# A change to a kernel

A Trainium2 kernel in Tile for eight cores. Each change is traced through the code before it is run; then its result is given, and at the end why.

## The inputs

From the reference program:

~~~python
D_MODEL = 1024
BATCH = 1
SEQ = 1024
DEPTH = 1
HEAD_DIM = 64
BLOCK_Q = 128
N_SB_HEADS = 4
DIL_PATTERNS = ((128, 1), (512, 4), (2048, 16))
N_DIL_GROUPS = len(DIL_PATTERNS)
N_DIL_HEADS = 4
N_FOX_HEADS = 4
N_DIFF_HEADS = 4
DIFF_QK_DIM = HEAD_DIM // 2
N_BRANCH = 4
BRANCH_WIDTH = 4 * HEAD_DIM
D_FF = 4 * D_MODEL
RMS_EPS = 1e-6
N_ALIBI = N_DIL_GROUPS * N_DIL_HEADS + N_DIFF_HEADS
SB_W = N_SB_HEADS * HEAD_DIM
DIL_W = N_DIL_GROUPS * N_DIL_HEADS * HEAD_DIM
FOX_W = N_FOX_HEADS * HEAD_DIM
DIFF_QK_W = N_DIFF_HEADS * 2 * DIFF_QK_DIM
DIFF_V_W = N_DIFF_HEADS * HEAD_DIM
GATE_W = N_BRANCH * D_MODEL
SPLIT_SIZES = (SB_W,) * 3 + (DIL_W,) * 3 + (FOX_W,) * 3 + (N_FOX_HEADS,) + (DIFF_QK_W, DIFF_QK_W, DIFF_V_W) + (GATE_W,)
D_IN = sum(SPLIT_SIZES)
SPLIT_OFFSETS = tuple(sum(SPLIT_SIZES[:i + 1]) for i in range(len(SPLIT_SIZES) - 1))
kernel_name = 'hybrid_gated_four_mixer_decoder'
_drawn_inputs = setup_float32
def setup_float32(seed: int = 0) -> dict:
    key = jax.random.key(0)
    ks = jax.random.split(key, 16)
    nrm = lambda k, shape, scale: jax.random.normal(k, shape, jnp.float32) * scale
    return {
        'x': nrm(ks[0], (BATCH, SEQ, D_MODEL), 1.0),
        'mix_norm_g': 1.0 + nrm(ks[1], (DEPTH, D_MODEL), 0.05),
        'w_in': nrm(ks[2], (DEPTH, D_MODEL, D_IN), D_MODEL ** -0.5),
        'b_forget': jax.random.uniform(ks[3], (DEPTH, N_FOX_HEADS), jnp.float32, 1.0, 4.0),
        'lambda_q1': nrm(ks[4], (DEPTH, DIFF_QK_DIM), 0.1),
        'lambda_k1': nrm(ks[5], (DEPTH, DIFF_QK_DIM), 0.1),
        'lambda_q2': nrm(ks[6], (DEPTH, DIFF_QK_DIM), 0.1),
        'lambda_k2': nrm(ks[7], (DEPTH, DIFF_QK_DIM), 0.1),
        'diff_norm_g': 1.0 + nrm(ks[8], (DEPTH, HEAD_DIM), 0.05),
        'w_branch': nrm(ks[9], (DEPTH, N_BRANCH, BRANCH_WIDTH, D_MODEL), BRANCH_WIDTH ** -0.5),
        'w_out': nrm(ks[10], (DEPTH, D_MODEL, D_MODEL), D_MODEL ** -0.5),
        'mlp_norm_g': 1.0 + nrm(ks[11], (DEPTH, D_MODEL), 0.05),
        'w_up': nrm(ks[12], (DEPTH, D_MODEL, D_FF), D_MODEL ** -0.5),
        'w_down': nrm(ks[13], (DEPTH, D_FF, D_MODEL), D_FF ** -0.5),
        'final_norm_g': 1.0 + nrm(ks[14], (D_MODEL,), 0.05),
    }
def setup_float32(seed=0):
    import zlib
    import numpy as np
    out = dict(_drawn_inputs(seed))
    spreads = {}
    factors = {'lambda_k1': 3.351, 'lambda_q2': 6.506, 'lambda_k2': 6.227, 'diff_norm_g': 2.957}
    for name, (base, spread) in spreads.items():
        noise = np.random.default_rng([zlib.crc32(name.encode()), seed]).standard_normal(out[name].shape)
        drawn = base * np.exp(spread * noise) if base else spread * noise
        out[name] = __import__('jax').numpy.asarray(drawn.astype(out[name].dtype))
    for name, factor in factors.items():
        out[name] = (out[name] * factor).astype(out[name].dtype)
    return out
def setup_inputs():
    return {k: jnp.asarray(v).astype(jnp.bfloat16) for k, v in setup_float32(0).items()}
~~~

## The kernel

This version passes the check below. Parts that the changes do not touch are left out, as marked.

~~~python
import numpy as np
import ml_dtypes
from concourse import mybir, bass
from concourse.replica_groups import get_dma_mask_from_physical, logical_to_physical_core_id
from concourse.libnrt import PhysicalAddress
AF = mybir.ActivationFunctionType
AL = mybir.AluOpType
AX = mybir.AxisListType
BF = mybir.dt.bfloat16
# ... lines 10 to 17 stand in the diff
def _masks():
    out = np.zeros((2, 128, len(MASKS), 128), np.float32)
    a = np.arange(128)
    row, col = a[:, None], a[None, :]
    for r in range(2):
        def put(n, v):
# ... lines 24 to 52 stand in the diff
        put("MONE", -np.ones((128, 128)))
    return _bf(out.reshape(2, 128, -1))
def _pieces(v):
    v = np.asarray(v, np.float64)
    hi = v.astype(ml_dtypes.bfloat16).astype(np.float64)
    mid = (v - hi).astype(ml_dtypes.bfloat16).astype(np.float64)
    lo = (v - hi - mid).astype(ml_dtypes.bfloat16).astype(np.float64)
    return [hi, mid, lo]
def _augs():
    q = np.zeros((8, 7, 6, 512))
    k = np.zeros((8, 7, 8, 512))
    i = np.arange(512)
    cls1 = np.concatenate([c + 2 * np.arange(256) for c in range(2)])
    cls2 = np.concatenate([c + 8 * np.arange(64) for c in range(8)])
# ... lines 67 to 91 left out
def kernel(tc, ins, outs):
    nc = tc.nc
    pe, act, dve, pool, sp = nc.tensor, nc.scalar, nc.vector, nc.gpsimd, nc.sync
    ET = mybir.EngineType
    GROUP = [list(range(8))]
    c_mask = nc.inline_tensor(_masks(), name="c_mask")
    c_id = nc.inline_tensor(_bf(np.eye(128)), name="c_id")
# ... lines 99 to 102 left out
    c_ab = nc.inline_tensor(np.array([[[-1.0, 0.0]], [[0.0, -1.0]]], np.float32), name="c_ab")
    w_in = ins["w_in"][0].rearrange("(k p) c -> p k c", p=128)
    DS = 32 ** -0.5
    with tc.sbuf_pool(name="cst", bufs=1) as cp, tc.sbuf_pool(name="main", bufs=1) as mp, \
            tc.psum_pool(name="ps", bufs=1) as pp:
        def bank(shape, dt=F32, name="T", tag="T"):
            return pp.tile(shape, dt, name=name, tag=tag, bufs={"T": 3, "O": 1, "gp": 2, "S": 2}[tag])
        def mt(shape, dt, name, off, bufs=1, tag=None):
            return mp.tile(shape, dt, name=name, tag=tag or name, bufs=bufs, offset=int(off * KB))
        xt = mt([128, 4, 1024], BF, "xt", 0)
        idt = cp.tile([128, 128], BF, name="idt")
        ident = idt[:]
# ... lines 115 to 121 stand in the diff
        act.dma_start(out=idt[:], in_=c_id[:, :])
        xv = ins["x"][0].rearrange("(j i r) d -> r j i d", r=2, i=128)
        for j in range(4):
            sp.dma_start(out=xt[:, j, :], in_=xv[bass.ds(pr, 1), j].rearrange("o i d -> (o i) d"))
        def wcol(dst, base):
            sp.dma_start(out=dst, in_=w_in[:, :, bass.ds(ph * 64 + base, 64)])
        for s, base in enumerate((512, 2304, 3584, 4356)):
            wcol(WV[:, :, s * 64:(s + 1) * 64], base)
        sp.dma_start(out=WV[:, :, 256:257], in_=w_in[:, :, bass.ds(ph + 3840, 1)])
        bases = (0, 3072, 256, 3328, 768, 3844, 1536, 4100, 1024, 1280, 1792, 2048, 2560, 2816)
        for s in (2, 3, 6, 7, 0, 1, 4, 5, 8, 9, 10, 11, 12, 13):
            wcol(W[:, :, s, :], bases[s])
        bfg = cp.tile([128, 1], BF, name="bfg")
        sp.dma_start(out=bfg[:], in_=ins["b_forget"][0:1, bass.ds(ph, 1)].broadcast_to([128, 1]))
        fc = cp.tile([128, 132], F32, name="fc")
        sp.dma_start(out=fc[:], in_=c_f[:, :])
# ... lines 138 to 146 stand in the diff
        sp.dma_start(out=KA[64:71].rearrange("p s c -> p (s c)"),
                     in_=c_ak[bass.ds(pid, 1)].rearrange("o p f -> (o p) f"))
        mk = cp.tile([128, len(MASKS), 128], BF, name="mk")
        def M(n, w=1):
            return mk[:, MI[n]:MI[n] + w, :].rearrange("p m c -> p (m c)")
        lamv = cp.tile([128, 4, 32], BF, name="lamv")
        for n, nm_ in enumerate(("lambda_q1", "lambda_k1", "lambda_q2", "lambda_k2")):
            sp.dma_start(out=lamv[:, n, :], in_=ins[nm_][0:1, :].broadcast_to([128, 32]))
        dg = cp.tile([128, 64], BF, name="dg")
        sp.dma_start(out=dg[:], in_=ins["diff_norm_g"][0:1, :].broadcast_to([128, 64]))
        g2T = cp.tile([128, 8], BF, name="g2T")
        sp.dma_start(out=g2T[:], in_=ins["mlp_norm_g"][0].rearrange("(k p) -> p k", p=128))
        xl = cp.tile([128, 1024], BF, name="xl")
        xlv = ins["x"][0].rearrange("(c i r) d -> c r i d", r=2, i=64)
        for p in range(2):
            sp.dma_start(out=xl[p * 64:(p + 1) * 64, :],
                         in_=xlv[bass.ds(pid, 1), p].rearrange("o i d -> (o i) d"))
        ar = act.partition_id()
# ... lines 165 to 168 left out
        def spin(n):
            for m in range(n):
                pe.matmul(bank([128, 512], name="spin", tag=("O", "gp")[m % 2])[:], lhsT=zero[:, 0:128], rhs=zero[:], start=True, stop=True)
# ... lines 172 to 182 left out
        hT = mt([128, 8, 512], BF, "hT", 34.25)
# ... lines 184 to 194 left out
        def scale(t):
# ... lines 196 to 236 left out
        def zstep(S):
            j0 = S % 4
# ... lines 239 to 246 left out
        act.activation(KA[0:64, 0, :], ps[64:128, :], AF.Copy)
        ps = proj(3, "S")
        dve.tensor_copy(KA[0:64, 2, :], ps[0:64, :])
        dve.tensor_copy(KA[0:64, 1, :], ps[64:128, :])
        moves = [(KA[0:64, 3:6, :], KA[0:64, 0:3, :]), (SBK[:, 1, :], SBK[:, 0, :]),
                 (Vt[:, 4:8], Vt[:, 0:4]), (fl[:, 4:8], fl[:, 0:4])]
        with tc.collective(replica_groups=GROUP, shared_outs=[m[0] for m in moves], sems=1, stream="pair") as cc:
            for arm in tc.SwitchCoreId([ET.Pool], n=512):
                peer = logical_to_physical_core_id(arm.logical ^ 1, arm.node_id_4)
                pa = PhysicalAddress.from_phys(peer, node_id=arm.node_id_4)
                mask = get_dma_mask_from_physical(int(arm) % 128, peer)
                for dst, src in moves:
                    cc.remote_dma(dst, src, remote_sem=cc.sems[0], pid=pa.pnc, routing_id=pa.rid, dma_engine_mask=mask)
            cc.wait_inc(cc.sems[0], 16 * len(moves), acquire=[m[0] for m in moves])
        ps = proj(0)
        act.activation(SBQ[:], ps[0:64, :], AF.Copy, scale=0.125)
# ... lines 263 to 269 stand in the diff
        dve.tensor_scalar(QA[32:64, 2, :], ps[96:128, :], DS, None, AL.mult)
        zstep(0)
        zstep(1)
        ps = proj(4)
        dve.tensor_scalar(QA[0:64, 4, :].rearrange("p (c m) -> p c m", c=2), perm(ps[0:64, :], 2), 0.125, None, AL.mult)
        dve.tensor_scalar(QA[0:64, 5, :].rearrange("p (c m) -> p c m", c=8), perm(ps[64:128, :], 8), 0.125, None, AL.mult)
# ... lines 276 to 278 left out
        pool.tensor_scalar(nbf[:], bfg[:], -1.0, None, AL.mult)
        fsp = cp.tile([128, 8], F32, name="fsp")
        act.activation(fsp[:], fl[:], AF.Softplus, scale=-1.0, bias=nbf[:])
        ps = proj(5)
        dve.tensor_copy(KA[0:64, 6, :].rearrange("p (c m) -> p c m", c=2), perm(ps[0:64, :], 2))
        dve.tensor_copy(KA[0:64, 7, :].rearrange("p (c m) -> p c m", c=8), perm(ps[64:128, :], 8))
# ... lines 285 to 318 left out
        wbr = mt([128, 2, 4, 1024], BF, "wbr", 142.75)
# ... lines 320 to 324 left out
        sp.dma_start(out=wo[:], in_=ins["w_out"][0].rearrange("(k p) d -> p k d", p=128))
        g3 = cp.tile([128, 1024], BF, name="g3")
        sp.dma_start(out=g3[:], in_=ins["final_norm_g"].rearrange("(o d) -> o d", o=1).broadcast_to([128, 1024]))
        wupv = ins["w_up"][0].rearrange("(k p) (f c) -> f p k c", p=128, c=512)
        wdnv = ins["w_down"][0].rearrange("(f q p) d -> f p q d", p=128, q=4)
        wup, wdn = [None] * 8, [None] * 8
        for f, off in ((5, 158.75), (6, 166.75), (0, 0), (1, 8), (2, 16), (3, 24), (4, 58.25)):
# ... lines 332 to 335 left out
        for j in range(1, 4):
            w = 512 - 128 * j
            pool.tensor_tensor(sp2[:, off2[j]:off2[j] + w], spt[:, j, 0:w], spt[:, 4 + j, 0:w], AL.add)
        lp = cp.tile([128, 2, 32], F32, name="lp")
        pool.tensor_tensor(lp[:], lamv[:, 0:4:2, :], lamv[:, 1:4:2, :], AL.mult)
        ls = cp.tile([128, 2], F32, name="ls")
        dve.tensor_reduce(ls[:], lp[:], AX.X, AL.add)
        le = cp.tile([128, 2], F32, name="le")
        act.activation(le[:], ls[:], AF.Exp)
        nlam = cp.tile([128, 1], F32, name="nlam")
        pool.tensor_tensor(nlam[:], le[:, 1:2], le[:, 0:1], AL.subtract)
        pool.tensor_scalar(nlam[:], nlam[:], -0.2, None, AL.add)
        dg8 = cp.tile([128, 64], F32, name="dg8")
        pool.tensor_scalar(dg8[:], dg[:], 0.8, None, AL.mult)
        nm = cp.tile([128, 6, 4], BF, name="nm")
        nmp = cp.tile([128, 3, 2, 2], BF, name="nmp")
# ... lines 352 to 358 stand in the diff
                pe.matmul(mr[0:1, j * 128:(j + 1) * 128], lhsT=nm[:, slot, j:j + 1], rhs=ident, start=True, stop=True)
            return mr
# ... lines 361 to 384 stand in the diff
        def smax_dil():
            for j in range(4):
                S = bank([128, 512], name="S", tag="S")
                f0 = 0 if j else 64
                view = S[:, 0:384].rearrange("p (o c) -> p o c", o=2)[:, :, f0:192]
                keys = KA[0:71, 2:6:3, :][:, :, max(0, 128 * j - 64):128 * j + 128]
# ... lines 391 to 410 stand in the diff
            act.activation(mrow[:], m0[0:1, :], AF.Copy)
            m1 = maxrow(4)
            dve.tensor_tensor(mrow[:].rearrange("o (m c) -> o m c", c=2), mrow[:].rearrange("o (m c) -> o m c", c=2),
                              m1[0:1, :].rearrange("o (c m) -> o m c", c=2), AL.min)
            m2 = maxrow(5)
            dve.tensor_tensor(mrow[:].rearrange("o (m c) -> o m c", c=8), mrow[:].rearrange("o (m c) -> o m c", c=8),
                              m2[0:1, :].rearrange("o (c m) -> o m c", c=8), AL.min)
            dve.tensor_copy(QA[64:65, 3, :], mrow[:])
            act.activation(QA[64:65, 4, :].rearrange("o (c m) -> o c m", c=2), perm(mrow[:], 2), AF.Copy)
            dve.tensor_copy(QA[64:65, 5, :].rearrange("o (c m) -> o c m", c=8), perm(mrow[:], 8))
        def newP():
            return mt([128, 512], BF, "PT", 97.75, bufs=5)
        def pv_dense(O, P, S, mix, n):
            j0 = S % 4
# ... lines 425 to 459 stand in the diff
                    pe.matmul(T[:, 0:w], lhsT=M(tri), rhs=spt[:, 4 * o2 + j0, 0:w], start=False, stop=j0 == 3 and o2 == 1)
                for j2 in range(j0 + 1, 4):
                    w2 = 512 - 128 * j2
                    pe.matmul(T[:, (j2 - j0) * 128:w], lhsT=M("MONE"), rhs=sp2[:, off2[j2]:off2[j2] + w2],
# ... lines 464 to 497 stand in the diff
                if s < 8:
                    j0 = s % 4
                    w = 192 if j0 < 3 else 128
                    pe.matmul(D[0:65, j0 * 128:j0 * 128 + w], lhsT=Vt[:, s, 1, 0:65], rhs=P[:, 0:w],
                              start=s == 0, stop=False, skip_group_check=True)
                    return
                b = s - 8
                c, mb = b // 2, b % 2
                w = 256 if mb == 0 else 128
                od1 = D[0:65, :].rearrange("v (m c) -> v c m", c=2)
                od2 = D[0:65, :].rearrange("v (m c) -> v c m", c=8)
                pe.matmul(od1[:, c, mb * 128:mb * 128 + w], lhsT=V12[:, 0, b, 0:65], rhs=P[:, 0:w],
# ... lines 510 to 518 stand in the diff
                    if k == 7:
                        act.activation(G[:, :, d, :], gp[:].rearrange("p (s i) -> p s i", s=8), AF.Tanh, scale=0.5)
                    if k % 2 == 1:
# ... lines 522 to 576 stand in the diff
            pool.tensor_tensor(dss[:], dss[:], mhalf[:, 0:4], AL.pow)
            yield
# ... lines 579 to 671 stand in the diff
        st = cp.tile([128, 8], F32, name="st")
        scr = mt([128, 1024], BF, "scr", 100.75)
        def resid(half):
            c = slice(half * 512, half * 512 + 512)
# ... lines 676 to 700 stand in the diff
            act.activation(scr[:, c], x1[:, c], AF.Square, accum_out=st[:, half:half + 1])
        dve.tensor_tensor(st[:, 2:3], st[:, 0:1], st[:, 1:2], AL.add)
        dve.tensor_scalar(st[:, 2:3], st[:, 2:3], 1.0 / 1024, 1e-6, AL.mult, AL.add)
# ... lines 704 to 718 stand in the diff
        for n, c in enumerate((slice(0, 512), slice(512, 768), slice(768, 1024))):
            for f in range(8):
                for q in range(4):
                    pe.matmul(dn[n][:], lhsT=aT[:, f, q, :], rhs=wdn[f][:, q, c],
                              start=f == 0 and q == 0, stop=f == 7 and q == 3)
            dve.scalar_tensor_tensor(x1[:, c], dn[n][:], st[:, 3:4], x1[:, c], AL.mult, AL.add)
            act.activation(scr[:, c], x1[:, c], AF.Square, accum_out=st[:, 4 + n:5 + n])
            dve.tensor_tensor(x1[:, c], x1[:, c], g3[:, c], AL.mult)
        dve.tensor_reduce(st[:, 7:8], st[:, 4:7], AX.X, AL.add)
        dve.tensor_scalar(st[:, 7:8], st[:, 7:8], 1.0 / 1024, 1e-6, AL.mult, AL.add)
        pool.tensor_tensor(st[:, 7:8], st[:, 7:8], mhalf[:, 0:1], AL.pow)
        parts = [slice(c * 256, c * 256 + 256) for c in range(4)]
        for n, c in enumerate(parts):
            if n % 2 == 0:
                dve.tensor_scalar(of[:, c], x1[:, c], st[:, 7:8], None, AL.mult)
# ... lines 734 to 737 left out
        with tc.collective(replica_groups=GROUP, shared_outs=[og[:]], sems=4) as cc:
            for arm in tc.SwitchCoreId([ET.Pool], n=512):
# ... lines 740 to 742 left out
                mask = get_dma_mask_from_physical(int(arm) % 128, root)
                for n, c in enumerate(parts):
                    cc.remote_dma(og[:, rank, c], of[:, c], remote_sem=cc.sems[n], pid=pa.pnc, routing_id=pa.rid,
                                  dma_engine_mask=mask)
                if rank == 0:
# ... lines 748 to 751 left out
                    for n, c in enumerate(parts):
                        cc.wait_inc(cc.sems[n], total, acquire=[og[:, :, c]])
# ... lines 754 to 758 left out
~~~

## The check

Each version is built for the chip and then run in the instruction-level simulator with its race detector on. The run must end, and the outputs must be finite and agree with the reference within bounds. A version can fail by a data race, a semaphore race, a deadlock, NaN or inf, wrong values, a read of memory that it has not written, or a refusal by the build. The simulator fills memory that was never written with NaN and refuses most reads of bytes that still belong to an earlier tile. Tile gives a tile its slot at its first write; tiles of one tag take their slots in the order in which the code first writes them, while other ready work may be reordered; a deadlock over slots is found when the kernel is built.

## Change 1, to the kernel above

~~~diff
--- before.py
+++ after.py
@@ -10,8 +10,9 @@
 F32 = mybir.dt.float32
 NEG = -1.0e30
 KB = 1024
-MASKS = ["SC0", "SC1", "TC0", "TC1", "ST0", "ST1", "SN0", "SN1", "D0S", "D0S_", "D0S__", "D0T", "D0T_", "D0T__",
-         "D1Sp", "D1Sd", "D1Td", "D1Tp", "D2S", "D2T", "UGE", "UOX", "UXO", "MONE"]
+MASKS = ["Z0", "Z1", "Z2", "SC0", "Z3", "Z4", "Z5", "SC1", "TC0", "TC1", "ST0", "ST1", "SN0", "SN1",
+         "D0S", "D0S_", "D0S__", "D0T", "D0T_", "D0T__", "D1Sp", "D1Sd", "D1Td", "D1Tp", "D2T", "D2S",
+         "UGE", "UOX", "UXO", "MONE"]
 MI = {n: i for i, n in enumerate(MASKS)}
 def _bf(a):
     return np.asarray(a, dtype=np.float32).astype(ml_dtypes.bfloat16)
@@ -24,29 +25,31 @@
             out[r, :, MI[n], :] = v
         def neg(ok):
             return np.where(ok, 0.0, NEG)
+        def cap(ok):
+            return np.where(ok, -NEG, 0.0)
         d0s, d0t = [], []
         for o in range(2):
             kr = r if o == 0 else 1 - r
             dS = 2 * (row - col) + r - kr
             dT = -2 * (row - col) + r - kr
             put(f"SC{o}", neg(dS >= 0))
-            put(f"TC{o}", neg(dT >= 0))
+            put(f"TC{o}", cap(dT >= 0))
             put(f"ST{o}", (dT > 0).astype(np.float32))
-            put(f"SN{o}", neg(dT > 0))
+            put(f"SN{o}", cap(dT > 0))
             kk = np.arange(-64, 128)[None, :]
             dd = 2 * (row - kk) + r - kr
             d0s.append(neg((dd >= 0) & (dd <= 128)))
             qq = np.arange(0, 192)[None, :]
             dd = 2 * (qq - row) + r - kr
-            d0t.append(neg((dd >= 0) & (dd <= 128)))
+            d0t.append(cap((dd >= 0) & (dd <= 128)))
         out[r, :, MI["D0S"]:MI["D0S"] + 3, :] = np.concatenate(d0s, 1).reshape(128, 3, 128)
         out[r, :, MI["D0T"]:MI["D0T"] + 3, :] = np.concatenate(d0t, 1).reshape(128, 3, 128)
         put("D1Sd", neg(row >= col))
         put("D1Sp", neg(col >= row))
-        put("D1Td", neg(col >= row))
-        put("D1Tp", neg(row >= col))
+        put("D1Td", cap(col >= row))
+        put("D1Tp", cap(row >= col))
         put("D2S", neg((row // 64 == col // 64) & (row >= col)))
-        put("D2T", neg((row // 64 == col // 64) & (col >= row)))
+        put("D2T", cap((row // 64 == col // 64) & (col >= row)))
         put("UGE", -(row >= col).astype(np.float32))
         put("UXO", -(2 * row + 1 - r >= 2 * col + r).astype(np.float32))
         put("UOX", -(2 * row + r >= 2 * col + 1 - r).astype(np.float32))
@@ -115,7 +118,8 @@
         gT = cp.tile([128, 8], BF, name="gT")
         W = mt([128, 8, 14, 64], BF, "W", 16)
         WV = mt([128, 8, 257], BF, "WV", 30)
-        WG = mt([128, 8, 1024], BF, "WG", 42.25)
+        WG = mt([128, 8, 768], BF, "WG", 42.25)
+        WG2 = mt([128, 8, 256], BF, "WG2", 54.25)
         pid = sp.partition_id()
         pr, ph = pid % 2, pid // 2
         act.dma_start(out=gT[:], in_=ins["mix_norm_g"][0].rearrange("(k p) -> p k", p=128))
@@ -138,9 +142,9 @@
         identf, upper = fc[:, 0:128], fc[0:4, 128:132]
         ab = cp.tile([4, 2], F32, name="ab")
         sp.dma_start(out=ab[:], in_=c_ab[bass.ds(pr, 1)].rearrange("a o c -> (a o) c").broadcast_to([4, 2]))
-        QA = mt([128, 6, 512], BF, "QA", 66.25)
-        SBQ = mt([64, 512], BF, "SBQ", 72.25)
-        KA = mt([128, 8, 512], BF, "KA", 73.25)
+        QA = mt([128, 6, 512], BF, "QA", 74.25)
+        SBQ = mt([64, 512], BF, "SBQ", 80.25)
+        KA = mt([128, 8, 512], BF, "KA", 66.25)
         SBK = mt([64, 2, 512], BF, "SBK", 81.25)
         sp.dma_start(out=QA[64:71].rearrange("p s c -> p (s c)"),
                      in_=c_aq[bass.ds(pid, 1)].rearrange("o p f -> (o p) f"))
@@ -263,7 +267,8 @@
         dve.tensor_scalar(QA[0:64, 0, :], ps[64:128, :], 0.125, None, AL.mult)
         act.dma_start(out=mk[:].rearrange("p m c -> p (m c)"),
                       in_=c_mask[bass.ds(ar % 2, 1)].rearrange("o p f -> (o p) f"))
-        act.dma_start(out=WG[:], in_=w_in[:, :, bass.ds((ar // 2) * 1024 + 4612, 1024)])
+        act.dma_start(out=WG[:], in_=w_in[:, :, bass.ds((ar // 2) * 1024 + 4612, 768)])
+        act.dma_start(out=WG2[:], in_=w_in[:, :, bass.ds((ar // 2) * 1024 + 5380, 256)])
         ps = proj(2)
         dve.tensor_scalar(QA[0:64, 3, :], ps[0:64, :], 0.125, None, AL.mult)
         dve.tensor_scalar(QA[0:32, 1, :], ps[64:96, :], DS, None, AL.mult)
@@ -352,7 +357,16 @@
         mrow = cp.tile([1, 512], F32, name="mrow")
         Y = mt([128, 4, 4, 64], BF, "Y", 118.75)
         rec = cp.tile([128, 4, 4], F32, name="rec")
-        G = mt([128, 8, 8, 64], BF, "G", 102.75)
+        G = mt([128, 8, 6, 64], BF, "G", 102.75)
+        junk = cp.tile([128, 512], BF, name="junk")
+        tm = cp.tile([128, 4], F32, name="tm")
+        MZ = M("Z0", 8).rearrange("p (o c) -> p o c", o=2)
+        def masked_max(out, scores, mask, init=3.0e38):
+            n = [int(v) for v in scores.shape[1:]]
+            jk = junk[:, 0:int(np.prod(n))]
+            if len(n) == 2:
+                jk = jk.rearrange("p (a b) -> p a b", a=n[0])
+            dve.tensor_tensor_reduce(jk, scores, mask, -1.0, init, AL.add, AL.min, out)
         def maxrow(slot):
             mr = bank([1, 512], name="mr")
             for j in range(4):
@@ -361,24 +375,24 @@
         def smax_dense(slot, ks):
             for j in range(4):
                 w = (j + 1) * 128
+                m = MZ[:, :, 512 - w:512]
                 S = None
                 for o in range(2):
                     if S is None or j >= 2:
                         S, c = bank([128, 512], name="S", tag="S"), 0
                     k0 = (ks + 3 * o) * 512
                     pe.matmul(S[:, c:c + w], lhsT=QA[0:71, slot, j * 128:(j + 1) * 128], rhs=KF[0:71, k0:k0 + w],
-                              start=c == 0, stop=False, skip_group_check=True)
+                              start=c == 0, stop=o == 1 or j >= 2, skip_group_check=True)
                     c += w
-                    pe.matmul(S[:, c - 128:c], lhsT=ident, rhs=M(f"SC{o}"), start=False, stop=o == 1 or j >= 2,
-                              skip_group_check=True)
-                    if j >= 2:
-                        dve.tensor_reduce(nmp[:, slot, j - 2, o:o + 1], S[:, 0:c], AX.X, AL.max, negate=True)
-                    elif o == 1:
-                        dve.tensor_reduce(nm[:, slot, j:j + 1], S[:, 0:c], AX.X, AL.max, negate=True)
+                    if j < 2:
+                        if o == 1:
+                            masked_max(nm[:, slot, j:j + 1], S[:, 0:c].rearrange("p (o c) -> p o c", o=2), m)
+                    elif o == 0:
+                        masked_max(tm[:, j:j + 1], S[:, 0:w], m[:, 0])
                     else:
-                        continue
-                    yield
-            dve.tensor_tensor(nm[:, slot, 2:4], nmp[:, slot, :, 0], nmp[:, slot, :, 1], AL.min)
+                        masked_max(nm[:, slot, j:j + 1], S[:, 0:w], m[:, 1], tm[:, j:j + 1])
+                    if j >= 2 or o == 1:
+                        yield
         def setmax(slot):
             mr = maxrow(slot)
             act.activation(QA[64:65, slot, :], mr[0:1, :], AF.Copy)
@@ -391,20 +405,17 @@
                 mask = M("D0S", 3).rearrange("p (o c) -> p o c", o=2)[:, :, f0:192]
                 pe.matmul(view, lhsT=QA[0:71, 3, j * 128:(j + 1) * 128], rhs=keys, start=True, stop=False,
                           skip_group_check=True)
-                pe.matmul(view, lhsT=ident, rhs=mask, start=False, stop=False, skip_group_check=True)
                 pe.matmul(S[:, 384:512], lhsT=QA[0:71, 5, j * 128:(j + 1) * 128],
-                          rhs=KA[0:71, 7, j * 128:(j + 1) * 128], start=False, stop=False, skip_group_check=True)
-                pe.matmul(S[:, 384:512], lhsT=ident, rhs=M("D2S"), start=False, stop=True, skip_group_check=True)
-                dve.tensor_reduce(nm[:, 3, j:j + 1], view, AX.XY, AL.max, negate=True)
-                dve.tensor_reduce(nm[:, 5, j:j + 1], S[:, 384:512], AX.X, AL.max, negate=True)
+                          rhs=KA[0:71, 7, j * 128:(j + 1) * 128], start=False, stop=True, skip_group_check=True)
+                masked_max(nm[:, 3, j:j + 1], view, mask)
+                masked_max(nm[:, 5, j:j + 1], S[:, 384:512], M("D2S"))
                 yield
                 c, b = j // 2, j % 2
                 w = (b + 1) * 128
                 S = bank([128, 512], name="S", tag="S")
                 pe.matmul(S[:, 0:w], lhsT=QA[0:71, 4, j * 128:(j + 1) * 128],
-                          rhs=KA[0:71, 6, c * 256:c * 256 + w], start=True, stop=False)
-                pe.matmul(S[:, 0:w], lhsT=ident, rhs=M("D1Sp", 2)[:, 256 - w:256], start=False, stop=True)
-                dve.tensor_reduce(nm[:, 4, j:j + 1], S[:, 0:w], AX.X, AL.max, negate=True)
+                          rhs=KA[0:71, 6, c * 256:c * 256 + w], start=True, stop=True)
+                masked_max(nm[:, 4, j:j + 1], S[:, 0:w], M("D1Sp", 2)[:, 256 - w:256])
                 yield
         def setmax_dil():
             m0 = maxrow(3)
@@ -425,35 +436,36 @@
             for j in range(j0, 4):
                 pe.matmul(O[:, j, 0:n], lhsT=P[:, (j - j0) * 128:(j - j0 + 1) * 128], rhs=Vt[:, S, mix, 0:n],
                           start=S == 0 and j == j0, stop=False, skip_group_check=True)
-        def pipelined(n, score, value):
-            pend = []
+        pend = []
+        def drain(n):
+            while len(pend) > n:
+                pend.pop(0)()
+        def pipelined(n, score, value, done=None):
             for S in range(n):
-                pend.append(score(S))
-                if S >= 2:
-                    value(S - 2, pend[S - 2])
+                P = score(S)
+                pend.append(lambda S=S, P=P: value(S, P))
+                if S == n - 1 and done is not None:
+                    pend.append(done)
+                drain(3)
                 yield
-            value(n - 2, pend[n - 2])
-            value(n - 1, pend[n - 1])
-            yield
-        def attn_dense(slot, ks, mix, O):
+        def attn_dense(slot, ks, mix, O, done):
             def score(S):
                 j0 = S % 4
                 w = 512 - 128 * j0
                 T = bank([128, 512])
                 pe.matmul(T[:, 0:w], lhsT=KA[0:71, ks + 3 * (S // 4), j0 * 128:(j0 + 1) * 128],
-                          rhs=QA[0:71, slot, j0 * 128:512], start=True, stop=False)
-                pe.matmul(T[:, 0:128], lhsT=ident, rhs=M(f"TC{S // 4}"), start=False, stop=True)
+                          rhs=QA[0:71, slot, j0 * 128:512], start=True, stop=True)
                 P = newP()
                 act.activation(P[:, 0:w], T[:, 0:w], AF.Exp)
+                pool.tensor_tensor(P[:, 0:128], P[:, 0:128], M(f"TC{S // 4}"), AL.min)
                 return P
-            return pipelined(8, score, lambda S, P: pv_dense(O(), P, S, mix, 65))
-        def attn_sb(O):
+            return pipelined(8, score, lambda S, P: pv_dense(O(), P, S, mix, 65), done)
+        def attn_sb(O, done):
             def score(S):
                 j0 = S % 4
                 w = 512 - 128 * j0
                 T = bank([128, 512])
                 pe.matmul(T[:, 0:w], lhsT=SBKf[:, S * 128:(S + 1) * 128], rhs=SBQ[:, j0 * 128:512], start=True, stop=False)
-                pe.matmul(T[:, 0:128], lhsT=ident, rhs=M(f"SN{S // 4}"), start=False, stop=False)
                 o = S // 4
                 for o2 in range(2):
                     tri = "UGE" if o2 == o else "UXO" if o == 0 else "UOX"
@@ -464,34 +476,34 @@
                               start=False, stop=j2 == 3)
                 P = newP()
                 act.activation(P[:, 0:w], T[:, 0:w], AF.Exp)
+                dve.tensor_tensor(P[:, 0:128], P[:, 0:128], M(f"SN{S // 4}"), AL.min)
                 return P
-            return pipelined(8, score, lambda S, P: pv_dense(O(), P, S, 0, 64))
-        def attn_dil(OD):
+            return pipelined(8, score, lambda S, P: pv_dense(O(), P, S, 0, 64), done)
+        def attn_dil(OD, done):
             def score0(S):
                 j0, o = S % 4, S // 4
                 w = 192 if j0 < 3 else 128
                 T = bank([128, 512])
                 pe.matmul(T[:, 0:w], lhsT=KA[0:71, 2 + 3 * o, j0 * 128:(j0 + 1) * 128],
-                          rhs=QA[0:71, 3, j0 * 128:j0 * 128 + w], start=True, stop=False)
-                pe.matmul(T[:, 0:w], lhsT=ident, rhs=M("D0T", 3)[:, o * 192:o * 192 + w], start=False, stop=True)
+                          rhs=QA[0:71, 3, j0 * 128:j0 * 128 + w], start=True, stop=True)
                 P = newP()
                 act.activation(P[:, 0:w], T[:, 0:w], AF.Exp)
+                dve.tensor_tensor(P[:, 0:w], P[:, 0:w], M("D0T", 3)[:, o * 192:o * 192 + w], AL.min)
                 return P
             def score1(b):
                 w = 256 if b % 2 == 0 else 128
                 T = bank([128, 512])
                 pe.matmul(T[:, 0:w], lhsT=KA[0:71, 6, b * 128:(b + 1) * 128], rhs=QA[0:71, 4, b * 128:b * 128 + w],
                           start=True, stop=False, skip_group_check=True)
-                pe.matmul(T[:, 0:w], lhsT=ident, rhs=M("D1Td", 2)[:, 0:w], start=False, stop=False, skip_group_check=True)
                 pe.matmul(T[:, 256:384], lhsT=KA[0:71, 7, b * 128:(b + 1) * 128], rhs=QA[0:71, 5, b * 128:(b + 1) * 128],
-                          start=False, stop=False, skip_group_check=True)
-                pe.matmul(T[:, 256:384], lhsT=ident, rhs=M("D2T"), start=False, stop=True, skip_group_check=True)
+                          start=False, stop=True, skip_group_check=True)
                 P = newP()
-                if w == 256:
-                    act.activation(P[:, 0:384], T[:, 0:384], AF.Exp)
-                else:
-                    act.activation(P[:, 0:128], T[:, 0:128], AF.Exp)
-                    act.activation(P[:, 256:384], T[:, 256:384], AF.Exp)
+                dst, src, cap = P[:, 0:384], T[:, 0:384], M("D1Td", 3)
+                if w == 128:
+                    dst, src = (v[:, 0:512].rearrange("p (a c) -> p a c", a=2)[:, :, 0:128] for v in (P, T))
+                    cap = mk[:, MI["D1Td"]:MI["D1Td"] + 3:2, :]
+                act.activation(dst, src, AF.Exp)
+                dve.tensor_tensor(dst, dst, cap, AL.min)
                 return P
             def value(s, P):
                 D = OD()
@@ -510,9 +522,9 @@
                           start=False, stop=False, skip_group_check=True)
                 pe.matmul(od2[:, 2 * b:2 * b + 2, :], lhsT=V12[:, 1, b, 0:65], rhs=P[:, 256:384],
                           start=False, stop=b == 3, skip_group_check=True)
-            return pipelined(12, lambda s: score0(s) if s < 8 else score1(s - 8), value)
+            return pipelined(12, lambda s: score0(s) if s < 8 else score1(s - 8), value, done)
         def gates():
-            for d in range(8):
+            for d in range(6):
                 gp = bank([128, 512], name="gate", tag="gp")
                 for k in range(8):
                     pe.matmul(gp[:], lhsT=WG[:, k, d * 128:(d + 1) * 128], rhs=hT[:, k, :], start=k == 0, stop=k == 7)
@@ -522,55 +534,60 @@
                         yield
         gate = gates()
         class Lazy:
-            def __init__(self, shape, name):
-                self.a, self.t = (shape, name), None
+            def __init__(self, shape, name, tag="O"):
+                self.a, self.t = (shape, name, tag), None
             def __call__(self):
                 if self.t is None:
-                    self.t = bank(self.a[0], name=self.a[1], tag="O")
+                    self.t = bank(self.a[0], name=self.a[1], tag=self.a[2])
                 return self.t
-        def run(main, side=None, every=1, fill=1):
+        def fill(n):
+            for _ in range(n):
+                next(gate, None)
+        def run(main, sides, fills):
             for n, _ in enumerate(main):
-                if side is not None:
+                fill(int(fills[n]))
+                for side in sides:
                     next(side, None)
-                if n % every == 0:
-                    for _ in range(fill):
-                        next(gate, None)
-            if side is not None:
+            for side in sides:
                 for _ in side:
                     pass
         def bc(ap):
             return ap.unsqueeze(2).broadcast_to([128, 4, 64])
-        run(smax_dense(1, 1), fill=2)
+        def smax_then_set(slot, ks):
+            yield from smax_dense(slot, ks)
+            setmax(slot)
+            yield
+        run(smax_dense(1, 1), [], "112211")
         vtp = bank([128, 4, 128], BF, name="vtp")
         for b in range(4):
             pe.transpose(vtp[:, b, :], VT[:, b * 128:(b + 1) * 128], ident)
         setmax(1)
         dve.tensor_copy(V12[:, 0, :, 0:64], vtp[:, :, 0:64])
         dve.tensor_copy(V12[:, 1, :, 0:64], vtp[:, :, 64:128])
-        next(gate, None)
-        next(gate, None)
-        O1 = Lazy([128, 4, 66], "O1")
-        run(attn_dense(1, 1, 3, O1), smax_dense(2, 1), every=4)
+        fill(1)
         df = cp.tile([128, 4, 64], F32, name="df")
-        setmax(2)
-        dve.reciprocal(rec[:, 0, :], O1()[:, :, 64])
-        dve.tensor_tensor(df[:], O1()[:, :, 0:64], bc(rec[:, 0, :]), AL.mult)
-        next(gate, None)
-        O2 = Lazy([128, 4, 66], "O2")
-        run(attn_dense(2, 1, 3, O2), smax_dense(0, 0), every=4)
-        setmax(0)
         df2 = cp.tile([128, 4, 64], F32, name="df2")
         dss = cp.tile([128, 4], F32, name="dss")
-        next(gate, None)
-        next(gate, None)
-        def diff_tail():
+        O1 = Lazy([128, 4, 66], "O1")
+        O2 = Lazy([128, 4, 66], "O2")
+        OF = Lazy([128, 4, 66], "OF")
+        OD = Lazy([66, 512], "OD", "gp")
+        OS = Lazy([128, 4, 66], "OS")
+        def done1():
+            dve.reciprocal(rec[:, 0, :], O1()[:, :, 64])
+            dve.tensor_tensor(df[:], O1()[:, :, 0:64], bc(rec[:, 0, :]), AL.mult)
+        def done2():
             dve.reciprocal(rec[:, 1, :], O2()[:, :, 64])
             dve.tensor_scalar(rec[:, 1, :], rec[:, 1, :], nlam[:], None, AL.mult)
             dve.tensor_tensor(df2[:], O2()[:, :, 0:64], bc(rec[:, 1, :]), AL.mult)
+        def diff_tail():
+            yield
+            yield
+            yield
             yield
             dve.tensor_tensor(df[:], df[:], df2[:], AL.add)
             yield
-            dve.tensor_tensor(df2[:], df[:], df[:], AL.mult)
+            pool.tensor_tensor(df2[:], df[:], df[:], AL.mult)
             yield
             dve.tensor_reduce(dss[:], df2[:], AX.X, AL.add)
             dve.tensor_scalar(dss[:], dss[:], 1.0 / 64, 1e-6, AL.mult, AL.add)
@@ -579,93 +596,112 @@
             dve.tensor_tensor(df[:], df[:], bc(dss[:]), AL.mult)
             yield
             dve.tensor_tensor(Y[:, :, 3, :], df[:], dg8[:].unsqueeze(1).broadcast_to([128, 4, 64]), AL.mult)
-            yield
-        OF = Lazy([128, 4, 66], "OF")
-        dtail = diff_tail()
-        side = smax_dil()
-        for n, _ in enumerate(attn_dense(0, 0, 2, OF)):
-            next(dtail, None)
-            next(side, None)
-            if n % 2 == 0:
-                next(gate, None)
-        for _ in side:
-            pass
-        setmax_dil()
-        dve.reciprocal(rec[:, 3, :], OF()[:, :, 64])
-        dve.tensor_tensor(Y[:, :, 2, :], OF()[:, :, 0:64], bc(rec[:, 3, :]), AL.mult)
-        for _ in range(4):
-            next(gate, None)
-        OD = Lazy([66, 512], "OD")
-        run(attn_dil(OD), every=2)
+        def donef():
+            dve.reciprocal(rec[:, 3, :], OF()[:, :, 64])
+            dve.tensor_tensor(Y[:, :, 2, :], OF()[:, :, 0:64], bc(rec[:, 3, :]), AL.mult)
         odS = mt([65, 512], F32, "odS", 120.75)
-        dve.tensor_copy(odS[:], OD()[0:65, :])
-        for _ in gate:
-            pass
-        GR = mt([128, 8, 8, 64], BF, "GR", 110.75)
+        def doned():
+            dve.tensor_copy(odS[:], OD()[0:65, :])
+        run(attn_dense(1, 1, 3, O1, done1), [smax_then_set(2, 1)], "01010110")
+        fill(1)
+        run(attn_dense(2, 1, 3, O2, done2), [smax_then_set(0, 0)], "01010110")
+        fill(1)
+        run(attn_dense(0, 0, 2, OF, donef), [smax_dil(), diff_tail()], "10101001")
+        fill(24)
+        GR = mt([128, 8, 6, 64], BF, "GR", 110.75)
         with tc.collective(replica_groups=GROUP, shared_outs=[GR[:]], sems=1) as cc:
             inc = cc.remote_dma_broadcast_einops(GR[:], G[:], remote_sem=cc.sems[0], rearrange="R p S d i -> S p R d i")
             cc.wait_inc(cc.sems[0], inc, acquire=[GR[:]])
+        for f, off in ((0, 42.25), (1, 66.25)):
+            wdn[f] = mt([128, 4, 1024], BF, f"wdn{f}", off)
         yp = [bank([128, 512], BF, name="yp", tag="S") for t in range(2)]
-        ysT = mt([128, 8, 2, 64], BF, "ysT", 34.25)
+        ysT = mt([128, 8, 2, 64], BF, "ysT", 122.75)
         def ytrans(t):
             for j in range(4):
                 pe.transpose(yp[t][:, j * 128:(j + 1) * 128], Y[:, j, 2 * t:2 * t + 2, :].rearrange("p u c -> p (u c)"), ident)
             dve.tensor_copy(ysT[:, :, t, :], yp[t][:].rearrange("p (s i) -> p s i", s=8))
-        OS = Lazy([128, 4, 66], "OS")
-        for n, _ in enumerate(attn_sb(OS)):
-            if n == 1:
-                ytrans(1)
-            if n == 3:
-                ot = bank([128, 4, 66], name="ot", tag="gp")
-                for j in range(4):
-                    pe.transpose(ot[:, j, 0:65], odS[:, j * 128:(j + 1) * 128], identf[0:65, 0:65])
-                dve.reciprocal(rec[:, 2, :], ot[:, :, 64])
-                dve.tensor_tensor(Y[:, :, 1, :], ot[:, :, 0:64], bc(rec[:, 2, :]), AL.mult)
+        sb, dil = attn_sb(OS, None), attn_dil(OD, doned)
+        next(sb)
+        setmax_dil()
+        for c in "sddsddsdddsdddsdds":
+            next(sb if c == "s" else dil)
+        for f in range(2):
+            sp.dma_start(out=wdn[f][:], in_=wdnv[f])
+        ytrans(1)
+        next(sb)
+        ot = bank([128, 4, 66], name="ot", tag="gp")
+        for j in range(4):
+            pe.transpose(ot[:, j, 0:65], odS[:, j * 128:(j + 1) * 128], identf[0:65, 0:65])
+        dve.reciprocal(rec[:, 2, :], ot[:, :, 64])
+        dve.tensor_tensor(Y[:, :, 1, :], ot[:, :, 0:64], bc(rec[:, 2, :]), AL.mult)
+        drain(0)
         dve.tensor_copy(Y[:, :, 0, :], OS()[:, :, 0:64])
         ytrans(0)
         yr = mt([128, 2, 8, 64], BF, "yr", 124.75)
         with tc.collective(replica_groups=GROUP, shared_outs=[yr[:]], sems=1) as cc:
             inc = cc.remote_dma_broadcast_einops(yr[:], ysT[:], remote_sem=cc.sems[0], rearrange="R p S t i -> S p t R i")
             cc.wait_inc(cc.sems[0], inc, acquire=[yr[:]])
+        G2 = mt([128, 8, 2, 64], BF, "G2", 88.75)
+        GR2 = mt([128, 8, 2, 64], BF, "GR2", 116.75)
+        for d in range(2):
+            gp = bank([128, 512], name="gate", tag="gp")
+            for k in range(8):
+                pe.matmul(gp[:], lhsT=WG2[:, k, d * 128:(d + 1) * 128], rhs=hT[:, k, :], start=k == 0, stop=k == 7)
+            act.activation(G2[:, :, d, :], gp[:].rearrange("p (s i) -> p s i", s=8), AF.Tanh, scale=0.5)
+        with tc.collective(replica_groups=GROUP, shared_outs=[GR2[:]], sems=1) as cc:
+            inc = cc.remote_dma_broadcast_einops(GR2[:], G2[:], remote_sem=cc.sems[0], rearrange="R p S d i -> S p R d i")
+            cc.wait_inc(cc.sems[0], inc, acquire=[GR2[:]])
         wup[7] = mt([128, 8, 512], BF, "wup7", 34.25)
-        sp.dma_start(out=wup[7][:], in_=wupv[7])
-        for f, off in enumerate((88.75, 42.25, 50.25, 66.25, 74.25, 142.75, 150.75, 126.75)):
+        for f, off in ((2, 88.75), (3, 50.25), (4, 74.25), (5, 142.75), (6, 150.75), (7, 126.75)):
             wdn[f] = mt([128, 4, 1024], BF, f"wdn{f}", off)
             sp.dma_start(out=wdn[f][:], in_=wdnv[f])
-        spin(12)
+            if f == 2:
+                sp.dma_start(out=wup[7][:], in_=wupv[7])
         mT = [bank([128, 4, 128], name="mT", tag="S") for _ in range(2)]
-        xo = [bank([128, 512], name="xo", tag="gp") for _ in range(2)]
         mS = mt([128, 8, 128], BF, "mS", 122.75)
-        def fold(n, half, gb):
+        def branch(t, d0, nd, outs_):
+            for d in range(nd):
+                for h in range(4):
+                    for u in range(2):
+                        c = (d0 + d) * 128
+                        o, first = outs_[u]
+                        pe.matmul(o[:, :, d, :], lhsT=wbr[u * 64:(u + 1) * 64, t, h, c:c + 128],
+                                  rhs=yr[u * 64:(u + 1) * 64, t, 2 * h:2 * h + 2, :],
+                                  start=first and h == 0 and d == 0, stop=h == 3, skip_group_check=True)
+        def gating(gate_, o, nd):
+            gb = mt([128, 2, nd * 64], BF, f"gb{nd}", 96.75 if nd == 4 else 100.75, bufs=4)
+            dve.scalar_tensor_tensor(gb[:], gate_.rearrange("p r d i -> p r (d i)"), 1.0,
+                                     o.rearrange("p r d i -> p r (d i)"), AL.add, AL.mult)
+            return gb
+        def fold(n, d0, nd, gb, first):
+            half, dd = d0 // 4, d0 % 4
             for r in range(2):
-                pe.matmul(mT[half][:, :, r * 64:(r + 1) * 64], lhsT=ident, rhs=gb[:, r],
-                          start=n == 0 and r == 0, stop=n == 3, skip_group_check=True)
+                pe.matmul(mT[half][:, dd:dd + nd, r * 64:(r + 1) * 64], lhsT=ident, rhs=gb[:, r],
+                          start=first and r == 0, stop=n == 3, skip_group_check=True)
             if n == 3:
-                act.activation(mS[:, half * 4:half * 4 + 4, :], mT[half][:], AF.Copy, scale=0.5)
+                act.activation(mS[:, d0:d0 + nd, :], mT[half][:, dd:dd + nd, :], AF.Copy, scale=0.5)
+        bA = [bank([128, 2, 4, 64], name="bp", tag="O" if n == 3 else "T") for n in range(4)]
+        bB = [bank([128, 2, 2, 2, 64], name="bq", tag="gp") for u in range(2)]
+        branch(0, 0, 4, [(bA[0], True), (bA[1], True)])
+        gA = [gating(GR[:, 2 * n:2 * n + 2, 0:4, :], bA[n][:], 4) for n in range(2)]
+        branch(1, 0, 4, [(bA[2], True), (bA[3], True)])
+        gA += [gating(GR[:, 2 * n:2 * n + 2, 0:4, :], bA[n][:], 4) for n in range(2, 4)]
+        for t in range(2):
+            branch(t, 4, 2, [(bB[u][:, t], t == 0) for u in range(2)])
+        bC = [bank([128, 2, 2, 2, 64], name="bq", tag="T") for u in range(2)]
+        for t in range(2):
+            branch(t, 6, 2, [(bC[u][:, t], t == 0) for u in range(2)])
+        gB = [gating(GR[:, 2 * n:2 * n + 2, 4:6, :], bB[n % 2][:, n // 2], 2) for n in range(4)]
+        for n in range(4):
+            fold(n, 0, 4, gA[n], n == 0)
+        for n in range(4):
+            fold(n, 4, 2, gB[n], n == 0)
+        gC = [gating(GR2[:, 2 * n:2 * n + 2, :, :], bC[n % 2][:, n // 2], 2) for n in range(4)]
+        xo = [bank([128, 512], name="xo", tag=tg) for tg in ("T", "O")]
         def wout(half, ks):
             for k in ks:
                 pe.matmul(xo[half][:], lhsT=mS[:, k, :], rhs=wo[:, k, half * 512:(half + 1) * 512],
                           start=k == 0, stop=k == 7)
-        gbs = []
-        for half in range(2):
-            for t in range(2):
-                bp = [bank([128, 2, 4, 64], name="bp", tag="T" if u == 0 or t == 0 else "O") for u in range(2)]
-                for d in range(4):
-                    for h in range(4):
-                        for u in range(2):
-                            c = (half * 4 + d) * 128
-                            pe.matmul(bp[u][:, :, d, :], lhsT=wbr[u * 64:(u + 1) * 64, t, h, c:c + 128],
-                                      rhs=yr[u * 64:(u + 1) * 64, t, 2 * h:2 * h + 2, :],
-                                      start=h == 0 and d == 0, stop=h == 3, skip_group_check=True)
-                for g in gbs:
-                    fold(*g)
-                gbs = []
-                for u in range(2):
-                    n = 2 * t + u
-                    gb = mt([128, 2, 256], BF, "gb", 96.75, bufs=2)
-                    dve.scalar_tensor_tensor(gb[:], GR[:, 2 * n:2 * n + 2, half * 4:half * 4 + 4, :].rearrange("p r d i -> p r (d i)"),
-                                             1.0, bp[u][:].rearrange("p r d i -> p r (d i)"), AL.add, AL.mult)
-                    gbs.append((n, half, gb))
         x1b = mt([128, 1024], BF, "x1b", 118.75)
         x1 = mt([128, 1024], F32, "x1", 110.75)
         h2T = mt([128, 8, 128], BF, "h2T", 120.75)
@@ -676,25 +712,37 @@
             dve.tensor_tensor(x1b[:, c], xo[half][:], xl[:, c], AL.add)
         hps = {}
         def flip(half):
-            hps[half] = hp = bank([128, 4, 128], BF, name="hp")
+            hps[half] = hp = bank([128, 4, 128], BF, name="hp", tag="gp")
             for k in range(4):
                 pe.transpose(hp[:, k, :], x1b[:, (half * 4 + k) * 128:(half * 4 + k + 1) * 128], ident)
         def h2(half):
             k4 = slice(half * 4, half * 4 + 4)
             dve.tensor_tensor(h2T[:, k4, :], hps[half][:], g2T[:, k4].unsqueeze(2).broadcast_to([128, 4, 128]), AL.mult)
+        ups = {}
+        def up(f, ks):
+            if f not in ups:
+                ups[f] = bank([128, 4, 128], name="ups")
+            for q in range(4):
+                for k in ks:
+                    pe.matmul(ups[f][:, q, :], lhsT=wup[f][:, k, q * 128:(q + 1) * 128], rhs=h2T[:, k, :],
+                              start=k == 0 and q == 0, stop=k == 7 and q == 3, skip_group_check=True)
         wout(0, range(4))
-        for g in gbs:
-            fold(*g)
-        wout(1, range(4))
-        wout(0, range(4, 8))
+        wout(1, range(2))
+        for n in range(4):
+            fold(n, 6, 2, gC[n], False)
+        wout(0, range(4, 6))
+        wout(1, range(2, 4))
+        wout(0, range(6, 8))
         resid(0)
         wout(1, range(4, 7))
         flip(0)
         wout(1, range(7, 8))
         h2(0)
         resid(1)
+        up(0, range(4))
         flip(1)
         h2(1)
+        up(1, range(4))
         for half in range(2):
             c = slice(half * 512, half * 512 + 512)
             dve.tensor_tensor(x1[:, c], xo[half][:], xl[:, c], AL.add)
@@ -704,15 +752,9 @@
         dve.reciprocal(st[:, 3:4], st[:, 2:3])
         aT = mt([128, 8, 4, 128], BF, "aT", 102.75)
         for f in range(8):
-            ups = bank([128, 4, 128], name="ups")
-            order = [(q, k) for q in range(4) for k in range(8)]
-            if f == 0:
-                order = [(q, k) for g in range(2) for q in range(4) for k in range(4 * g, 4 * g + 4)]
-            for n, (q, k) in enumerate(order):
-                pe.matmul(ups[:, q, :], lhsT=wup[f][:, k, q * 128:(q + 1) * 128], rhs=h2T[:, k, :],
-                          start=n == 0, stop=n == 31, skip_group_check=True)
+            up(f, range(4, 8) if f < 2 else range(8))
             rl = mt([128, 4, 128], BF, "rl", 98.75, bufs=2)
-            act.activation(rl[:], ups[:], AF.Relu)
+            act.activation(rl[:], ups[f][:], AF.Relu)
             dve.tensor_tensor(aT[:, f], rl[:], rl[:], AL.mult)
         dn = [bank([128, 512], name="dn", tag="gp"), bank([128, 256], name="dn", tag="gp"), bank([128, 256], name="dn", tag="O")]
         of = mt([128, 1024], BF, "of", 118.75, tag="x1b")
~~~

### Trace

1. Hunks in order.
- `MASKS` grows from 24 to 30 entries; eight leading slots serve `MZ`, and `D2T` now precedes `D2S`.
- `_masks`: the `T`-side masks and `SN` become caps (1e30 or 0).
- `WG` is split into `WG` (768 columns) and `WG2` (256 columns, offset 54.25).
- `QA`, `SBQ`, `KA` change offsets; the gate load becomes two DMAs.
- `G` shrinks to six slices; `junk`, `tm`, `masked_max` are new.
- `smax_dense`, `smax_dil`: mask matmuls go; one DVE reduce adds the mask.
- `pipelined` uses one shared `pend` with `drain(3)`; the attention functions take `done` and apply `AL.min` to `P`.
- `fill`, `Lazy` tags, `done1`, `done2`, `donef`, `doned` are new and `run` is rewritten; `OD` moves to tag `gp`.
- `sb` and `dil` are interleaved; `ytrans`, `ot`, `drain(0)` follow.
- A second gate exchange (`G2`, `GR2`), other `wdn` loads, new branch, fold, `up` code.

2. Mask layout. `M("Z0", 8)` covers Z0 Z1 Z2 SC0 Z3 Z4 Z5 SC1, so `MZ` is two halves of 512. At j=0, w=128, the slice 384:512 is SC0 and SC1. At j=3, w=512, the slice is three zero blocks and then the diagonal. The zero blocks are written by `np.zeros`. `M("D1Td", 3)` is D1Td, D1Tp, D2T, matching columns 0:384. For w=128 the stride-2 slice takes D1Td and D2T, against P columns 0:128 and 256:384. The shapes agree.

3. `masked_max`. At j=0 the scores are [128,2,128] in PSUM, the mask is SBUF, and `junk` is viewed as [128,2,128]. Only one tensor input is in PSUM, as the Trainium skill's PSUM page requires. With scale -1 and `AL.min`, the result is min(-(s+mask)), the negated masked maximum. For j=2, o=0 writes `tm[:, 2:3]` and o=1 takes it as its start; Tile orders that same-engine dependency. The second j<2 matmul has `start=False` at columns left clear by the first and overwrites. This part holds.

4. Does removing the additive mask let exp grow? A forbidden score may exceed the row maximum, and `act.activation(P...)` may give a large value or inf. The following min with cap 0 yields 0, and an allowed P is about at most 1 against 1e30. An inf would be confined to `P` before its min, and `pv_dense` reads `P` after it. Whether the magnitude arises depends on left-out slopes.

5. Space. `WG` is 8×768×2 = 12288 bytes, 42.25 to 54.25; `WG2` is 4096 bytes, ending at 58.25. `KA` is 66.25 to 74.25, `QA` to 80.25, `SBQ` to 81.25. `GR` ends at 116.75 and `GR2` at 118.75, where `Y` starts. The cst growth is about 2.5 KiB; its total cannot be formed.

6. Does `pend` keep the `PT` slots sufficient? After each step at most three entries remain, so a new score makes four live `P` tiles against `bufs=5`. Accumulators under tag `O`: after attn 1 `pend` is [v6, v7, done1], so O1 is read before `value(0)` of attn 2 first writes O2. No slot cycle appears there.

7. `diff_tail`. After attn 2 `pend` is [v6, v7, done2]. In attn 0, S=0 pops v6, S=1 pops v7, S=2 pops done2. The tail yields four times (n=0..3) and adds `df2` at n=4, after done2 wrote it. That closes.

8. Now `doned`, the only printed writer of `odS`: `dve.tensor_copy(odS[:], OD()[0:65, :])`. Is it traced before the `ot` transposes? At entry `pend` is [v6, v7, donef]. `next(sb)` is sb0 and pops v6. The string "sddsddsdddsdddsdds" has six s and twelve d: sb1 to sb6 and dil0 to dil11. Every step appends one and pops one, so the length stays 3. First trips: sb1 pops v7, dil0 pops donef, dil1 pops sb0. A middle trip, dil4 (after sb3): the list [dil2, dil3, sb3] takes dil4 and pops dil2.

9. Last trips. The tail is sb5, dil10, dil11, sb6. Before dil11 the list is [dil9, sb5, dil10]. dil11 appends its value and `doned`, giving five; `drain(3)` pops dil9 and sb5, leaving [dil10, dil11, doned]. sb6 appends and pops dil10: [dil11, doned, sb6]. The separate `next(sb)` after `ytrans(1)` appends sb7 and pops dil11: [doned, sb6, sb7]. `attn_sb` has `done=None`, so no extra entry pushes the list.

10. The next lines are `ot = bank(...)` and `pe.transpose(ot[:, j, 0:65], odS[:, j * 128:(j + 1) * 128], identf[0:65, 0:65])`. `drain(0)`, which alone runs `doned`, comes three statements later. So all four transposes read `odS` before its only write. Tile derives dependencies from traced order, so the copy becomes a later writer, not a producer. The bytes 120.75 to 122.75 are not `odS` data at that point: the tile has not even been given a slot by a write.

11. Is there another writer of `odS`? No printed line writes it otherwise, and it is created within this hunk, so left-out lines before it cannot. The effect is certain on every schedule. The consequence downstream is Y's branch 1 from bad data, if the run got that far.

12. Remaining places. `wdn[1]` at 66.25 overlays `KA`, and its DMA is traced after the last dil score. `wup[7]` overlays `hT` after the WG2 gates. PSUM: bA takes three T and O, bB two gp, bC two T after `gA[0]`, `gA[1]` release theirs; xo takes T and O. In bB, t=1 lands on columns whose bits are clear, so it overwrites. `fold` for d0=6 relies on the same property after d0=4 started the bank. `gb4` and `gb2` occupy 96.75 to 102.75 after `PT` is spent. These hold.

13. Weighing. The one certain fault is the transpose of `odS` ahead of `doned`, left waiting because the queue keeps three entries and only two sb steps follow dil11. It is met on every schedule, as a read of a tile not yet written. A NaN report or a build complaint about the same read is the less likely label; a possible inf before the min ranks below. The forecast is failure by an unwritten read.

Verdict before the run: it reads memory that it has not written, or goes out of bounds (chance of passing: 4 in 100).

### Result

The version was refused by the build.

~~~text
AssertionError: tensor_tensor on nc.gpsimd: min with in0 dt.bfloat16, in1 dt.bfloat16 and out dt.bfloat16 has no Pool-engine datapath: with a floating-point out the Pool engine runs only pow, or add, subtract and mult on floating-point inputs (neuron-cc: NCC_IBIR766 "the Pool engine only supports pow/add/subtract/mult for float TensorTensor", or NCC_IXCG966 / NCC_IXCG083 when in0 is a 32- or 64-bit integer); use nc.vector.tensor_tensor
~~~

## Trying a fix

The message names an elementwise `min` on `nc.gpsimd` with both inputs and the output in bf16. The only such line is the change's `pool.tensor_tensor(P[:, 0:128], P[:, 0:128], M(f"TC{S // 4}"), AL.min)` in `attn_dense`; `newP()` and `mk` are both bf16. With floating output, Pool's `tensor_tensor` has only pow, add, subtract and mult. The cap needs an engine whose `tensor_tensor` has `min`: `dve`, as `attn_sb` and `attn_dil` use. The other printed Pool `tensor_tensor` calls use permitted operations. Steps 8 to 10 hold a second fault hidden behind the refusal: after sb7, `pend` is [doned, sb6, sb7], while the `ot` transposes read `odS` before `drain(0)`. `drain(2)` straight after that `next(sb)` writes `odS` in time and leaves the two sb values queued.

~~~diff
--- before.py
+++ after.py
@@ -458,5 +458,5 @@
                 P = newP()
                 act.activation(P[:, 0:w], T[:, 0:w], AF.Exp)
-                pool.tensor_tensor(P[:, 0:128], P[:, 0:128], M(f"TC{S // 4}"), AL.min)
+                dve.tensor_tensor(P[:, 0:128], P[:, 0:128], M(f"TC{S // 4}"), AL.min)
                 return P
             return pipelined(8, score, lambda S, P: pv_dense(O(), P, S, mix, 65), done)
@@ -630,4 +630,5 @@
         ytrans(1)
         next(sb)
+        drain(2)
         ot = bank([128, 4, 66], name="ot", tag="gp")
         for j in range(4):
~~~

The cap now runs where `tensor_tensor` has `min`, and `doned` is traced before the first transpose of `odS`. All dil values precede `doned` in the queue, so `OD` is complete. `drain(2)` leaves the count of live `P` tiles as it was, and `OD` and `ot` fit the two `gp` slots. What may still fail is a further hidden fault: overflow in `exp` before the cap, the cst total, which grows by about 2.5 KiB, or an overlap with a left-out tile. The printed offsets and bank counts close. Chance of passing: 77 in 100.

The patched version produced NaN or inf.

~~~text
concourse.bass_interp.WorkerFailure: Worker process crashed during simulation: 1 (exit code 1), 2 (exit code 1), 3 (exit code 1), 4 (exit code 1), 5 (exit code 1), 6 (exit code 1)
Worker 1 raised bass_rust.NonfiniteError: dt.float32@T_3008_set:[[512, 128], [1, 192]]_acted has 2075 nonfinite elements, 8.443196614583332%
(The other workers' errors are in this exception's `raised`, and on stderr.)
~~~

### A second try, on top of the first

The first try's faults are gone; a further one, hidden by the refusal, now shows. Worker 1 reports an activation result of 128 by 192, and 2075 of 24576 elements are the printed 8.44 percent. Among the printed `Exp` calls only `score0` has width 192. The change removed the additive mask in front of it, so forbidden scores reach `Exp` raw; the later `AL.min` caps `P` only after fp32 has overflowed, above about 88. Likely the left-out position terms rise for future keys: 2075 is about a triangle of side 64, the far corner. `score1` and the diagonal block in `attn_dense` have the same order. A repair must bound scores before `Exp`: a minimum with 80 on `dve` leaves allowed scores alone and keeps the caps. `attn_sb` likely needs none, having only scores and subtracted sums.

~~~diff
--- before.py
+++ after.py
@@ -457,4 +457,5 @@
                           rhs=QA[0:71, slot, j0 * 128:512], start=True, stop=True)
                 P = newP()
+                dve.tensor_scalar(T[:, 0:128], T[:, 0:128], 80.0, None, AL.min)
                 act.activation(P[:, 0:w], T[:, 0:w], AF.Exp)
                 dve.tensor_tensor(P[:, 0:128], P[:, 0:128], M(f"TC{S // 4}"), AL.min)
@@ -488,4 +489,5 @@
                           rhs=QA[0:71, 3, j0 * 128:j0 * 128 + w], start=True, stop=True)
                 P = newP()
+                dve.tensor_scalar(T[:, 0:w], T[:, 0:w], 80.0, None, AL.min)
                 act.activation(P[:, 0:w], T[:, 0:w], AF.Exp)
                 dve.tensor_tensor(P[:, 0:w], P[:, 0:w], M("D0T", 3)[:, o * 192:o * 192 + w], AL.min)
@@ -503,4 +505,5 @@
                     dst, src = (v[:, 0:512].rearrange("p (a c) -> p a c", a=2)[:, :, 0:128] for v in (P, T))
                     cap = mk[:, MI["D1Td"]:MI["D1Td"] + 3:2, :]
+                dve.tensor_scalar(src, src, 80.0, None, AL.min)
                 act.activation(dst, src, AF.Exp)
                 dve.tensor_tensor(dst, dst, cap, AL.min)
~~~

`Exp` of 80 is about 5.5e34, finite in fp32 and bf16, and the zero cap then erases it. Allowed scores sit near or below zero after the row maximum is subtracted, so they do not change. The clamp writes fp32 PSUM in place, adds no tile, and skips the unwritten columns in `score1`. The run now reaches code not yet simulated, the second gate exchange and the new folds, so an overlap or wrong value there is the main risk. Chance of passing: 80 in 100.

The patched version passed the check.

The run confirms that the patched version builds and passes; it was not run on a chip. The patch cures all three faults for the check and keeps the caps and `pend`. It gives up Pool for the dense cap and adds a `dve` clamp between matmul and `Exp` at three sites. No run tested `drain(2)` or the clamps in `attn_dense` and `score1` alone. The clamp serves the check: without it, the later minimum with cap 0 would already turn an infinite forbidden value into 0. Blaming position terms and sparing `attn_sb` guess at left-out lines.

## Why change 1 failed

The rule that decides the first fault comes from the message: with a floating-point output, the Pool engine's `tensor_tensor` runs only pow, or add, subtract and mult on floating-point inputs. The assertion fires as the instruction is built. Before the change these lines had no elementwise minimum: an identity matmul added the mask to the scores in PSUM.

That same matmul protected `Exp`. A cap applied after `Exp` cannot repair an overflow for this check, because the simulator refuses the activation's own nonfinite result before the minimum is reached. To pass it, the forbidden scores must be bounded before `Exp`.

Deferred work has a rule of its own: a producer held in `pend` is traced only when it is popped, so it must be popped before its consumer is traced. Before the change, the copy into `odS` was a plain statement right after `run(attn_dil(OD), every=2)`, ahead of the transposes.

On a chip. The build refuses this version, so no program exists and nothing reaches a chip.

The trace in hindsight. Step 1 is true but incomplete. It wrote "the attention functions take `done` and apply `AL.min` to `P`" and so dropped the engine: `attn_dense` names `pool`, the other sites `dve`. Step 3 checked the operands of `masked_max` against the PSUM rule, but no step asked whether Pool can run a minimum. This `AL.min` was the only one of its kind among the printed Pool calls, which was a hint, though the rule itself is only in the message.

Step 4 rightly asked whether `Exp` may give inf. It then held that an inf "would be confined to `P` before its min", and step 13 ranked it low. The run of the first try shows that the check stops at the activation's result, so the later minimum gives no protection there.

Step 8 is false where it writes "Every step appends one and pops one": the step of dil11 appends two and pops two, as step 9 counts. The queue states of steps 8 to 10 recount correctly otherwise, and the early read of `odS` is a real second fault. Its own outcome was not run: the build stopped earlier, and both tries carry `drain(2)`. Step 13 is false where it calls this "the one certain fault" and says that it is met on every schedule: the Pool minimum is refused while the kernel is being built, so no schedule is reached.

To carry over. When a change adds elementwise work on `pool`, check each operation with its dtypes against what Pool's `tensor_tensor` runs: by this message, a floating-point output allows only pow, or add, subtract and mult on floating-point inputs. Do this per call site, since sibling calls with the same operation may name another engine. When a mask moves from before an `Exp` to after it, check also that the unmasked scores cannot overflow the `Exp` itself.
